# A change to a kernel

A Trainium2 kernel in Tile. Each change is traced through the code before it is run; then its result is given, and at the end why.

## The inputs

From the reference program:

~~~python
D_MODEL = 1024
BATCH = 1
SEQ = 256
DEPTH = 1
ATT_Q_HEADS = 8
ATT_KV_HEADS = 2
ATT_HEAD_DIM = 64
WINDOW = 128
ATT_BLOCK = 128
GLA_HEADS = 4
GLA_DK = 64
GLA_DV = 128
GLA_GATE_RANK = 16
GLA_GATE_NORMALIZER = 16.0
GLA_CHUNK = 64
N_EXPERTS = 32
TOP_K = 4
D_EXPERT = 1024
SWIGLU_LIMIT = 7.0
SWIGLU_ALPHA = 1.702
MOE_BLOCK = 128
NORM_EPS = 1e-6
ATT_WIDTH = ATT_Q_HEADS * ATT_HEAD_DIM
ATT_KV_WIDTH = ATT_KV_HEADS * ATT_HEAD_DIM
GLA_K_WIDTH = GLA_HEADS * GLA_DK
GLA_V_WIDTH = GLA_HEADS * GLA_DV
MIX_WIDTH = ATT_WIDTH + GLA_V_WIDTH
IN_SPLITS = (ATT_WIDTH, ATT_KV_WIDTH, ATT_KV_WIDTH, GLA_K_WIDTH, GLA_K_WIDTH, GLA_V_WIDTH, GLA_V_WIDTH, GLA_GATE_RANK)
IN_WIDTH = 2 * ATT_WIDTH + 2 * ATT_KV_WIDTH + 2 * GLA_K_WIDTH + 2 * GLA_V_WIDTH + GLA_GATE_RANK - ATT_WIDTH
D_FF = 2816
A_HEADS = 8
A_HEAD_DIM = 64
A_WIDTH = A_HEADS * A_HEAD_DIM
MOBA_BLOCK = 256
MOBA_TOPK = 3
Q_CHUNK = 64
G_GROUPS = 8
G_CHUNK = 128
G_WIDTH = 512
G_GROUP_DIM = G_WIDTH // G_GROUPS
def setup_inputs(seed=0):
    out = dict(first_inputs(seed))
    for name, value in second_inputs(seed + 1).items():
        if name != "x":
            out[name + "_2"] = value
    return out
def setup_inputs(seed=0):
    import zlib
    import numpy as np
    out = dict(_drawn_inputs(seed))
    spreads = {}
    factors = {'g_post_mix': 4.626,
     'g_post_ffn': 8.0,
     'g_gla_norm': 2.715,
     'sinks': 4.359,
     'b_router': 3.606,
     'b_mlp1': 7.807,
     'b_mlp2': 8.0,
     'ffn1_norm_2': 2.792,
     'mix_norm_2': 2.812,
     'gmlp_ln_g_2': 8.0,
     'gmlp_ln_b_2': 45.82,
     'gmlp_b_s_2': 3.798,
     'b_gate_2': 8.0,
     'ffn2_norm_2': 3.149}
    for name, (base, spread) in spreads.items():
        noise = np.random.default_rng([zlib.crc32(name.encode()), seed]).standard_normal(out[name].shape)
        drawn = base * np.exp(spread * noise) if base else spread * noise
        out[name] = __import__('jax').numpy.asarray(drawn.astype(out[name].dtype))
    for name, factor in factors.items():
        out[name] = (out[name] * factor).astype(out[name].dtype)
    return out
~~~

## The kernel

This version passes the check below. Parts that the changes do not touch are left out, as marked.

~~~python
from contextlib import ExitStack
import numpy as np
import concourse.bass as bass
import concourse.tile as tile
from concourse import mybir
from concourse.bass import ds
from concourse._compat import with_exitstack
F32 = mybir.dt.float32
F32R = mybir.dt.float32r
BF16 = mybir.dt.bfloat16
I32 = mybir.dt.int32
U32 = mybir.dt.uint32
AF = mybir.ActivationFunctionType
OP = mybir.AluOpType
AX = mybir.AxisListType
ET = mybir.EngineType
T = 256
D = 1024
KD = D // 128
NE = 32
CAP = 64
FF = 2816
NF = FF // 128
EPS = 1e-6
NEG = -3.0e38
GB = 2
NA = 4
NB = 2
NC = 4
ND = 2
IN2 = (6, 7, 8, 9, 0, 1, 2, 3, 4, 5)
@with_exitstack
def body(ctx: ExitStack, tc: tile.TileContext, I, out, dbg=None, n_experts=NE):
    nc = tc.nc
    dbg = dbg or {}
    def dump(name, ap):
        if name in dbg:
            nc.gpsimd.dma_start(dbg[name], ap)
    const = ctx.enter_context(tc.tile_pool(name="const", bufs=1))
    xpool = ctx.enter_context(tc.tile_pool(name="xres", bufs=2))
    ring = ctx.enter_context(tc.tile_pool(name="ring", bufs=1))
    rst = ctx.enter_context(ExitStack())
    mconst = rst.enter_context(tc.tile_pool(name="mconst", bufs=1))
    b13 = mconst.tile([128, 2 * D], BF16, name="b13")
    oh3 = mconst.tile([128, NE], BF16, name="oh3")
    b2 = mconst.tile([32, D], F32, name="b2")
    psA = ctx.enter_context(tc.tile_pool(name="psA", bufs=4, space=bass.MemoryType.PSUM))
    psW = ctx.enter_context(tc.tile_pool(name="psW", bufs=4, space=bass.MemoryType.PSUM))
    ctx.enter_context(tc.manual_schedule())
    def acc(name):
        return psA.tile([128, 512], F32, name=name, tag="acc")
    def wps(name):
        return psW.tile([128, 512], F32, name=name, tag="w")
    chunks = []
    state = {"loaded": 0}
    slots = [(ring, "chunk", NA, 10 ** 9)] * NA
    slot_of = {}
    tiles = {}
    where = {}
    def add(key, *parts):
        where[key] = len(chunks)
        chunks.append(parts)
    def load_more():
        while state["loaded"] < len(chunks) and slots:
            i = state["loaded"]
            s = slots.pop(0)
            if i >= s[3]:
                continue
            t = s[0].tile([128, 2048], F32, name="chunk", tag=s[1], bufs=s[2])
            tiles[i] = t
            slot_of[i] = s
            for view, src in chunks[i]:
                nc.sync.dma_start(view(t), src)
            state["loaded"] += 1
    def raw(key):
        return tiles[where[key]]
    def done(key):
        slots.append(slot_of[where[key]])
        load_more()
    def more_slots(stack, name, n, limit, side="left"):
        pool = stack.enter_context(tc.tile_pool(name=name, bufs=1, side=side))
        slots.extend([(pool, name, n, limit)] * n)
        load_more()
    def flat(n):
        return lambda t: t[:, :n]
    def cols(nk, n):
        return lambda t: t[:, :nk * n].rearrange("p (k n) -> p k n", n=n)
    def by_k(w, c0, n):
        return w[:, c0:c0 + n].rearrange("(k p) n -> p k n", p=128)
# ... lines 90 to 95 left out
    for key in seq:
# ... lines 97 to 110 left out
    def add_ffn(n):
        g, u, d = (I[f"ffn{n}_w_{s}_2"][0] for s in ("gate", "up", "down"))
        for p in range(NF // 2):
            add(("g", n, p), (cols(KD, 256), by_k(g, p * 256, 256)))
            add(("u", n, p), (cols(KD, 256), by_k(u, p * 256, 256)))
            add(("d", n, p), (cols(2, 1024), d[p * 256:(p + 1) * 256, :].rearrange("(f p) d -> p f d", p=128)))
# ... lines 117 to 128 left out
    x_tok = xpool.tile([128, 2, D], F32, name="x_tok", tag="x")
    nc.sync.dma_start(x_tok, I["x"][0].rearrange("(a p) d -> p a d", p=128))
    vecs = const.tile([128, 128], F32, name="vecs")
# ... lines 132 to 137 left out
        src = I[name] if len(I[name].shape) == 1 else I[name][0]
        nc.scalar.dma_start(vecs[r:r + n, :], src.rearrange("(c p) -> c p", p=128))
        r += n
    cvec = const.tile([32, 128], F32, name="cvec")
# ... lines 142 to 144 left out
    def bcast(name, n, src):
        t = const.tile([128, n], F32, name=name)
        nc.scalar.dma_start(t, bass.AP(tensor=src.tensor, offset=src.offset, ap=[[0, 128], [1, n]]))
        return t
# ... lines 149 to 151 left out
    w_ga = const.tile([128, KD, 16], F32, name="w_ga")
    nc.scalar.dma_start(w_ga, w_in[:, 2304:2320].rearrange("(k p) n -> p k n", p=128))
    w_up = const.tile([32, 256], F32, name="w_up")
# ... lines 155 to 157 left out
    w_rt = const.tile([128, KD, NE], F32, name="w_rt")
    nc.scalar.dma_start(w_rt, I["w_router"][0].rearrange("(k p) n -> p k n", p=128))
    ident = const.tile([128, 128], F32, name="ident")
    ones = const.tile([128, 128], F32, name="ones")
    avg = const.tile([128, 128], F32, name="avg")
    upper = const.tile([128, 128], F32, name="upper")
    strict = const.tile([128, 128], F32, name="strict")
    ublk = const.tile([128, 128], F32, name="ublk")
# ... lines 166 to 168 left out
    nc.gpsimd.affine_select(ident, ones, pat, OP.is_equal, 0.0, base=0, channel_multiplier=-1)
    nc.gpsimd.affine_select(upper, ones, pat, OP.is_ge, 0.0, base=0, channel_multiplier=-1)
    nc.gpsimd.affine_select(strict, ones, pat, OP.is_gt, 0.0, base=0, channel_multiplier=-1)
    nc.vector.tensor_copy(ublk, upper)
    nc.vector.memset(ublk[0:64, 64:128], 0.0)
    over32 = const.tile([128, 1], F32, name="over32")
    nc.vector.memset(over32, 1.0 / 32.0)
    fold = const.tile([128, NE], F32, name="fold")
    for q in range(4):
        nc.vector.tensor_copy(fold[32 * q:32 * q + 32, :], ident[0:32, 0:32])
    ublk_i = const.tile([128, 128], I32, name="ublk_i")
    nc.vector.tensor_copy(ublk_i, ublk)
    zero = const.tile([128, 128], F32, name="zero")
    nc.vector.memset(zero, 0.0)
    mask1 = const.tile([128, 384], F32, name="mask1")
    mask2 = const.tile([128, 384], F32, name="mask2")
# ... lines 185 to 192 left out
    def iota(name, n, base, mult=0):
        t = const.tile([128, n], F32, name=name)
        nc.gpsimd.iota(t, pattern=[[1, n]], base=base, channel_multiplier=mult,
                       allow_small_or_imprecise_dtypes=True)
        return t
# ... lines 198 to 200 left out
    tokid = const.tile([128, 2], F32, name="tokid")
    nc.gpsimd.iota(tokid, pattern=[[128, 2]], base=0, channel_multiplier=1, allow_small_or_imprecise_dtypes=True)
    def transpose(dst, src):
        nc.tensor.transpose(dst, src, ident)
    def split(pool, src, shape, name, tag, bufs, hi_view=None):
        hi = pool.tile(shape, F32R, name=name + "h", tag=tag + "h", bufs=bufs)
        lo = pool.tile(shape, F32R, name=name + "l", tag=tag + "l", bufs=bufs)
        nc.scalar.activation(hi, src, AF.Copy)
        nc.vector.tensor_tensor(lo, src, hi.bitcast(F32), op=OP.subtract)
        return hi, lo
    def mm3(ps, wl, xl, nk, first=True, k0=0):
        (wh, wo), (xh, xo) = wl, xl
        for k in range(nk):
            for a, b in ((wh(k), xh[:, k0 + k, :]), (wh(k), xo[:, k0 + k, :]), (wo(k), xh[:, k0 + k, :])):
                nc.tensor.matmul(ps, a, b, start=first, stop=False, skip_group_check=True)
                first = False
    def rsqrt(pool, v, n, name):
        h = pool.tile([128, n], I32, name=name + "h", tag=name + "h", bufs=1)
        y = pool.tile([128, n], F32, name=name, tag=name, bufs=2)
        a = pool.tile([128, n], F32, name=name + "a", tag=name + "a", bufs=1)
        nc.vector.tensor_scalar(h, v.bitcast(I32), 1, None, op0=OP.arith_shift_right)
        nc.vector.tensor_scalar(y.bitcast(I32), h, -1.0, 1597463007.0, op0=OP.mult, op1=OP.add)
        for _ in range(3):
            nc.vector.tensor_tensor(a, y, y, op=OP.mult)
            nc.vector.scalar_tensor_tensor(a, a, -0.5, v, op0=OP.mult, op1=OP.mult)
            nc.vector.scalar_tensor_tensor(y, a, 1.5, y, op0=OP.add, op1=OP.mult)
        return y
    class Rstd:
        def __init__(self, pool, ps):
            self.pool, self.ps = pool, ps
            self.p = None
        def add(self, c, square):
            if self.p is None:
                self.p = self.ps("st")
            g = c % 4
            nc.tensor.matmul(self.p[32 * g:32 * g + 32, :T], avg[:, 0:32], square, start=(c < 4), stop=(c >= 4),
                             tile_position=(0, 32 * g), skip_group_check=True)
        def tokens(self):
            pool = self.pool
            part = pool.tile([128, T], F32, name="part", tag="part", bufs=1)
            nc.vector.tensor_copy(part, self.p[:, :T])
            q = self.ps("st2")
            for b in range(2):
                nc.tensor.matmul(q[:, b:b + 1], part[:, b * 128:(b + 1) * 128], over32[:, 0:1], start=(b == 0),
                                 stop=(b == 1), skip_group_check=True)
            v = pool.tile([128, 2], F32, name="var", tag="var", bufs=1)
            nc.vector.tensor_scalar(v, q[:, 0:2], EPS, None, op0=OP.add)
            self.y = rsqrt(pool, v, 2, "rsq")
            return self.y
        def rows(self):
            u = self.ps("st3")
            for b in range(2):
                nc.tensor.matmul(u[:, b * 128:(b + 1) * 128], self.y[:, b:b + 1].to_broadcast([128, 128]), ident,
                                 start=(b == 0), stop=(b == 1), skip_group_check=True)
            return u[:, :T]
    def gain_split(pool, x, gain):
        hi = pool.tile([128, KD, T], F32R, name="nhi", tag="nhi", bufs=1)
        lo = pool.tile([128, KD, T], F32R, name="nlo", tag="nlo", bufs=1)
        for c in range(KD):
            nc.scalar.activation(hi[:, c, :], x[:, c, :], AF.Copy, scale=gain(c))
            nc.vector.scalar_tensor_tensor(lo[:, c, :], x[:, c, :], gain(c), hi[:, c, :].bitcast(F32),
                                           op0=OP.mult, op1=OP.subtract)
        return hi, lo
    def rstd_of(pool, x):
        sq = pool.tile([128, KD, T], F32, name="sq", tag="sq", bufs=1)
        st = Rstd(pool, acc)
        for c in range(KD):
            if c % 2 == 0:
                nc.scalar.activation(sq[:, c:c + 2, :], x[:, c:c + 2, :], AF.Square)
            st.add(c, sq[:, c, :])
        st.tokens()
        rs = pool.tile([128, T], F32, name="rs", tag="rs", bufs=2)
        nc.vector.tensor_copy(rs, st.rows())
        return rs
    def down3(banks, w, xh, xl, first):
        wh, wl = w
        for c in range(KD):
            o = banks[c // 2][:, (c % 2) * 256:(c % 2) * 256 + 256]
            cs = slice(c * 128, (c + 1) * 128)
            f = first and c % 2 == 0
            for a, b in ((wh[:, cs], xh), (wh[:, cs], xl), (wl[:, cs], xh)):
                nc.tensor.matmul(o, a, b, start=f, stop=False, skip_group_check=True)
                f = False
    def rows2(units, key):
        units.plan(key, lambda t: t[:, 0:1024], False)
        units.plan(key, lambda t: t[:, 1024:2048], True)
    class Attention:
        def __init__(self, pool, qT, kT, v_tok, v_col, mask, sink, hi, lo):
            self.pool, self.qT, self.kT, self.v, self.v_col = pool, qT, kT, v_tok, v_col
            self.mask, self.sink, self.hi, self.lo = mask, sink, hi, lo
            self.S, self.PT = {}, {}
        def scores(self, i):
# ... lines 293 to 300 left out
            S = self.S[i] = pool.tile([128, 2, 384], F32, name="S", tag="S", bufs=2)
            st = pool.tile([128, 5, 2, 2], F32, name="attst", tag="attst", bufs=2)
# ... lines 303 to 324 left out
        def values(self, i):
            S = self.S.pop(i)
            PT = self.pool.tile([128, 2, 3, 128], F32, name="PT", tag="PT", bufs=1)
# ... lines 328 to 345 left out
    class Units:
        def __init__(self, pool, bufs, ahead):
            self.pool, self.bufs, self.ahead = pool, bufs, ahead
            self.items, self.got, self.next = [], {}, 0
        def plan(self, key, view, last, spec=None):
            self.items.append((key, view, last, spec))
        def emit_to(self, n):
            while self.next < min(n, len(self.items)):
                key, view, last, spec = self.items[self.next]
                src = view(raw(key))
                hi = self.pool.tile([128, 1024], F32R, name="uh", tag="uh", bufs=self.bufs)
                lo = self.pool.tile([128, 1024], F32R, name="ul", tag="ul", bufs=self.bufs)
# ... lines 358 to 364 left out
        def get(self, i):
            self.emit_to(i + 1 + self.ahead)
            return self.got.pop(i)
    def wview(n):
        return lambda w: (lambda k: w[:, k * n:(k + 1) * n])
    def pair(u, n=128, off=0):
        h, l = u
        return (lambda k: h[:, k * n + off:k * n + off + 128], lambda k: l[:, k * n + off:k * n + off + 128])
    modT = const.tile([128, 48], F32, name="modT")
    vT = const.tile([128, 128], F32, name="vT")
    gs = const.tile([128, 4, 8], F32, name="gs")
    lbias = const.tile([128, NE], F32, name="lbias")
    xT = xpool.tile([128, KD, T], F32, name="xT", tag="x")
    def whole(j):
        return lambda t: t.rearrange("p (k n) -> p k n", n=256)[:, :, j * 128:(j + 1) * 128]
    def twice(j):
        return lambda t: t.rearrange("p (k n) -> p k n", n=256)[:, :, j * 64:(j + 1) * 64][:, :, None, :] \
            .to_broadcast([128, KD, 2, 64])
    def k128(t):
        return t.rearrange("p (k n) -> p k n", n=128)
    def k264(t):
        return t.rearrange("p (k s n) -> p k s n", s=2, n=64)
    with ExitStack() as ph:
        P = ph.enter_context(tc.tile_pool(name="pre", bufs=1, side="right"))
        mixh = P.tile([128, 8, T], F32R, name="mixh")
        mixl = P.tile([128, 8, T], F32R, name="mixl")
# ... lines 391 to 393 left out
        Y = S0.enter_context(tc.tile_pool(name="h1", bufs=1, side="right"))
        h1h = Y.tile([128, KD, T], F32R, name="h1h")
        h1l = Y.tile([128, KD, T], F32R, name="h1l")
        E = S2.enter_context(tc.tile_pool(name="early", bufs=1, side="right"))
        more_slots(S2, "ring0", 4, KD, side="right")
        sq = E.tile([128, KD, T], F32, name="sq")
# ... lines 400 to 403 left out
        cT = P.tile([128, 8], F32, name="cT")
        nc.vector.tensor_copy(cT, p[:, 128:136])
        ce = P.tile([128, 8], F32, name="ce")
        nc.scalar.activation(ce, cT, AF.Sigmoid)
        cpad = P.tile([128, KD, 32], F32, name="cpad")
# ... lines 409 to 418 left out
        modp = {}
        def modulate(i, ks):
            if 0 in ks:
                modp[i] = acc("modp")
            p = modp[i]
            for k in ks:
                w = raw(("ada", i, k))
                for g in range(4):
                    nc.tensor.matmul(p[32 * g:32 * g + 32, :], cpad[:, k, :], w[:, g * 512:(g + 1) * 512],
                                     start=(k == 0), stop=(k == KD - 1), tile_position=(0, 32 * g))
                done(("ada", i, k))
        def modulated(i):
            ms = P.tile([128, 512], F32, name="ms", tag="ms", bufs=1)
            nc.vector.tensor_copy(ms, modp.pop(i))
            pt = acc("modt")
            for b in range(4):
                transpose(pt[:, b * 128:(b + 1) * 128], ms[:, b * 128:(b + 1) * 128])
            r0 = row["b_ada"] + 16 * i
            nc.vector.tensor_tensor(modT[:, 16 * i:16 * i + 16].rearrange("p (g b) -> p b g", g=4),
                                    pt.rearrange("p (b g r) -> p b g r", b=4, g=4)[:, :, :, 0],
                                    vT[:, r0:r0 + 16].rearrange("p (g b) -> p b g", g=4), op=OP.add)
# ... lines 440 to 456 left out
        for c in range(KD + 1):
            if c < KD:
                t = ts[c] = E.tile([128, T], F32, name="nt", tag="nt", bufs=3)
# ... lines 460 to 464 left out
        Z = S0.enter_context(tc.tile_pool(name="att", bufs=1, side="right"))
        Y = S1.enter_context(tc.tile_pool(name="proj", bufs=1, side="right"))
        U = Units(Y, 3, 2)
# ... lines 468 to 476 left out
        qT = P.tile([128, 4, T], F32, name="qT", tag="qT")
        kT = P.tile([128, 2, T], F32, name="kT", tag="kT")
        gqT = P.tile([128, 2, T], F32, name="gqT", tag="gqT")
        gkT = P.tile([128, 2, T], F32, name="gkT", tag="gkT")
        av = P.tile([128, 2, 128], F32, name="av", tag="av")
        gv = P.tile([128, 2, 512], F32, name="gv", tag="gv")
        sgT = P.tile([128, 4, T], F32, name="sgT", tag="sgT")
        A = Attention(Z, qT, lambda i: kT[:, i // 2, :], av, lambda h: 64 * (h // 4), mask1, sink_b,
                      mixh[:, 0:4, :], mixl[:, 0:4, :])
        def to_tok(src, dst):
            pt = wps("tt")
            for b in range(2):
                transpose(pt[:, b * 128:(b + 1) * 128], src[:, b * 128:(b + 1) * 128])
            nc.vector.tensor_copy(dst, pt[:, :256].rearrange("p (b c) -> p b c", b=2))
        def logit_shift():
            p = wps("lb")
            for k in range(KD):
                nc.tensor.matmul(p[:, 0:NE], modT[:, 24 + k:25 + k].to_broadcast([128, 128]), w_rt[:, k, :],
                                 start=(k == 0), stop=(k == KD - 1))
            nc.vector.tensor_tensor(lbias, p[:, 0:NE], rout_b, op=OP.add)
        def first_biases():
            for n in range(0, 2 * D, 512):
                ns = slice(n, n + 512)
                b1 = Y.tile([32, 512], F32, name="b1", tag="b1", bufs=2)
# ... lines 501 to 503 left out
                for q in (1, 2):
                    bp = Y.tile([32, 512], BF16, name="bp", tag="bp", bufs=2)
# ... lines 506 to 514 left out
        bT = Z.tile([128, 8, 64], F32, name="bT")
        gl = Z.tile([128, 512], F32, name="gl")
        qs, ks, kd, qe = (Z.tile([128, 2, T], F32, name=n) for n in ("qs", "ks", "kd", "qe"))
        dec = Z.tile([128, 8], F32, name="dec")
        AT = Z.tile([128, 4, 2, 128], F32, name="AT")
        nc.gpsimd.memset(AT, 0.0)
        kdt = Z.tile([128, 2, 2, 128], F32, name="kdt")
        sts = Z.tile([128, 3, 2, 256], F32, name="sts")
        nc.gpsimd.memset(sts, 0.0)
        o_sb = Z.tile([128, 2, 4, 128], F32, name="o_sb")
        ss = Z.tile([128, 8], F32, name="ss")
        wgh, wgl = split(Y, w_ga, [128, KD, 16], "wga", "wga", 1)
        def gla_gate():
            pg = wps("gap")
            mm3(pg[0:16, :T], (lambda k: wgh[:, k, :], lambda k: wgl[:, k, :]), (h1h, h1l), KD)
            gaT = P.tile([32, T], F32, name="gaT")
# ... lines 531 to 536 left out
            ge = Z.tile([128, 512], F32, name="ge", tag="gexp", bufs=2)
# ... lines 538 to 542 left out
        def gla_sums():
            pb = wps("bp")
            for j in range(2):
                for b in range(2):
                    nc.tensor.matmul(pb[:, j * 256 + b * 128:j * 256 + (b + 1) * 128],
                                     gl[:, b * 256 + j * 128:b * 256 + (j + 1) * 128], ublk,
                                     start=(j == 0 and b == 0), stop=False, skip_group_check=True)
            nc.vector.tensor_copy(bT, pb.rearrange("p (n t) -> p n t", t=64))
            dump("bT", bT)
            nc.scalar.activation(dec, bT[:, :, 63], AF.Exp)
        def gla_scale():
            def g64(t):
                return t.rearrange("p j (n t) -> p (j n) t", t=64)
            mid = bT[:, :, 31:32].to_broadcast([128, 8, 64])
            last = bT[:, :, 63:64].to_broadcast([128, 8, 64])
            for dst, src, a, b in ((qs, gqT, bT, mid), (ks, gkT, mid, bT), (kd, gkT, last, bT), (qe, gqT, bT, None)):
                t = Z.tile([128, 8, 64], F32, name="gexp", tag="gexp", bufs=2)
# ... lines 560 to 598 left out
        def gla_out(b):
# ... lines 600 to 611 left out
            scr = Z.tile([128, 4, 128], F32, name="scr", tag="gexp", bufs=2)
            nc.scalar.activation(scr, po.rearrange("p (h v) -> p h v", h=4), AF.Square, scale=128.0 ** -0.5)
            nc.vector.tensor_reduce(ss[:, b * 4:b * 4 + 4], scr, axis=AX.X, op=OP.add)
        def gla_norm():
            nc.vector.tensor_scalar(ss, ss, EPS, None, op0=OP.add)
            r = rsqrt(Z, ss, 8, "gr")
            for b in range(2):
                for h in range(4):
                    nc.vector.scalar_tensor_tensor(o_sb[:, b, h, :], o_sb[:, b, h, :], r[:, b * 4 + h:b * 4 + h + 1],
                                                   glan_b, op0=OP.mult, op1=OP.mult)
        def gla_end(h):
            pt = wps("ot")
            for b in range(2):
                transpose(pt[:, b * 128:(b + 1) * 128], o_sb[:, b, h, :])
            of = Z.tile([128, T], F32, name="of", tag="of", bufs=2)
            nc.vector.scalar_tensor_tensor(of, pt[:, :T], 0.5, sgT[:, h, :], op0=OP.mult, op1=OP.mult)
            nc.scalar.activation(mixh[:, 4 + h, :], of, AF.Copy)
            nc.vector.tensor_tensor(mixl[:, 4 + h, :], of, mixh[:, 4 + h, :].bitcast(F32), op=OP.subtract)
        def pieces(*f):
            def run():
                for g in f:
                    g()
            return run
        def m(i, *ks):
            return lambda: modulate(i, ks)
        after = {
# ... lines 638 to 651 left out
        for u in range(19):
# ... lines 653 to 658 left out
            elif u == 6 or 11 <= u < 15:
                tmp = Y.tile([128, T], F32, name="vtmp", tag="vtmp", bufs=2)
# ... lines 661 to 676 left out
        Y = S3.enter_context(tc.tile_pool(name="wout", bufs=1, side="right"))
# ... lines 678 to 682 left out
        U = Units(Y, 2, 1)
# ... lines 684 to 694 left out
    with ExitStack() as ph:
        P = ph.enter_context(tc.tile_pool(name="moe", bufs=1, side="right"))
        RS = ph.enter_context(ExitStack())
        R = RS.enter_context(tc.tile_pool(name="route", bufs=1, side="right"))
        more_slots(rst, "ringc", NC, state["moe_end"])
        hth = P.tile([128, 2, D], F32R, name="hth")
        htl = P.tile([128, 2, D], F32R, name="htl")
        q1 = P.tile([128, 2, NE], F32, name="q1")
        gt2 = P.tile([128, 2, NE, 2], F32, name="gt2")
        nit = P.tile([128, NE], I32, name="nit")
        def select(qsl, n, tag="sel", bufs=2):
            sel = P.tile([128, 2, n, CAP], F32R, name="sel", tag=tag, bufs=bufs)
            for b in range(2):
                nc.vector.tensor_tensor(sel[:, b, 0:n, :], slot1[:, None, :].to_broadcast([128, n, CAP]),
                                        qsl(b).to_broadcast([128, n, CAP]), op=OP.is_equal)
            return sel
        def gather(sel, n, tag="xg", bufs=2):
            xg = P.tile([128, KD, n * CAP], F32, name="xg", tag=tag, bufs=bufs)
            w = n * CAP
            for c in range(0, KD, 2):
                p = wps("xgp")
                f = True
                for a in range(2):
                    for b in range(2):
                        for h in (hth, htl):
                            nc.tensor.matmul(p[:, a * w:(a + 1) * w], h[:, b, (c + a) * 128:(c + a + 1) * 128],
                                             sel[:, b, 0:n, :], start=f, stop=False, skip_group_check=True)
                            f = False
                for a in range(2):
                    nc.scalar.activation(xg[:, c + a, 0:w], p[:, a * w:(a + 1) * w], AF.Identity,
                                         bias=modT[:, 24 + c + a:25 + c + a])
            return xg
        def group_select(gi):
            e0 = gi * GB
            n = min(GB, n_experts - e0)
            return select(lambda b: q1[:, b, e0:e0 + n][:, :, None], n)
        def group(gi):
            sel = group_select(gi)
            return sel, gather(sel, min(GB, n_experts - gi * GB))
        ysq = R.tile([128, KD, T], F32, name="ysq")
        yg = R.tile([128, KD, T], F32, name="yg")
# ... lines 736 to 745 left out
        x1 = xpool.tile([128, KD, T], F32, name="x1", tag="x")
# ... lines 747 to 760 left out
        lpart = R.tile([128, T], F32, name="lpart")
# ... lines 762 to 767 left out
        rt = R.tile([128, 2, NE], F32, name="rt")
# ... lines 769 to 778 left out
        v8 = R.tile([128, 2, 8], F32, name="v8")
        i8 = R.tile([128, 2, 8], U32, name="i8")
        if8 = R.tile([128, 2, 8], F32, name="if8")
# ... lines 782 to 786 left out
        oh = R.tile([128, 2, 4, NE], F32, name="oh")
        M = R.tile([128, 2, NE], F32, name="M")
# ... lines 789 to 799 left out
        ex = R.tile([128, 2, 4], F32, name="ex")
        es = R.tile([128, 2, 2], F32, name="esum")
# ... lines 802 to 811 left out
        cur = sel0, gather(sel0, min(GB, n_experts))
        og = R.tile([128, 2, 4, NE], F32, name="og")
# ... lines 814 to 820 left out
        ni = R.tile([128, 2, NE], F32, name="ni")
# ... lines 822 to 826 left out
        gd = R.tile([128, 2, NE], F32, name="gd")
        gT = P.tile([32, T], F32, name="gT")
# ... lines 829 to 836 left out
        o_ps = [acc("moe_o") for _ in range(4)]
        def o_view(c):
            return o_ps[c // 2][:, (c % 2) * 256:(c % 2) * 256 + 256]
        def slots_of(e, sel, j, tg, sg):
            pm = wps("pm")
            for b in range(2):
                for c in range(2):
                    nc.tensor.matmul(pm[64 * c:64 * c + 64, 0:2], sel[:, b, j, :].bitcast(F32), gt2[:, b, e, :],
                                     start=(b == 0), stop=(b == 1), skip_group_check=True)
            nc.vector.tensor_copy(tg, pm[:, 0:2])
            if sg is not None:
                nc.vector.tensor_scalar(sg, iota_t, pm[:, 0:1], None, op0=OP.is_equal)
        def up_start(e):
            us = [wps("u0"), wps("u1")]
            for r in range(2):
                for c in range(2):
                    nc.tensor.matmul(us[r][64 * c:64 * c + 64, :], oh3[:, e:e + 1].to_broadcast([128, CAP]),
                                     b13[:, (2 * r + c) * 512:(2 * r + c + 1) * 512], start=True, stop=False,
                                     skip_group_check=True)
            return us
        def up_k(us, e, k, xg, j):
            w = raw(("m1", e, k))
            for r in range(2):
                for c in range(2):
                    nc.tensor.matmul(us[r][64 * c:64 * c + 64, :], xg[:, k, j * CAP:(j + 1) * CAP],
                                     w[:, (2 * r + c) * 512:(2 * r + c + 1) * 512], start=False,
                                     stop=(k == KD - 1), skip_group_check=True)
        def up(e, *xs):
            us = [up_start(e) for _ in xs]
            for k in range(KD):
                for u, (xg, j) in zip(us, xs):
                    up_k(u, e, k, xg, j)
            return us
        def glu(us):
            a_sb = P.tile([128, 2, 256], F32, name="a_sb", tag="a_sb", bufs=2)
            for r in range(2):
                uv = us[r].rearrange("p (f s) -> p f s", s=2)
                g = P.tile([128, 256], F32, name="g", tag="g", bufs=2)
                s = P.tile([128, 256], F32, name="s", tag="s", bufs=2)
                l = P.tile([128, 256], F32, name="l", tag="l", bufs=2)
                nc.vector.tensor_scalar(g, uv[:, :, 0], 7.0, None, op0=OP.min)
                nc.scalar.activation(s, g, AF.Sigmoid, scale=1.702)
                nc.vector.tensor_scalar(l, uv[:, :, 1], -7.0, 7.0, op0=OP.max, op1=OP.min)
                nc.vector.tensor_tensor(g, g, s, op=OP.mult)
                nc.vector.scalar_tensor_tensor(a_sb[:, r, :], l, 1.0, g, op0=OP.add, op1=OP.mult)
            return a_sb
        def turn(a_sb, aT):
            pt = wps("apt")
            for r in range(2):
                for h in range(2):
                    transpose(pt[:, (2 * r + h) * 128:(2 * r + h + 1) * 128], a_sb[:, r, h * 128:(h + 1) * 128])
                nc.scalar.activation(aT[:, r * 256:(r + 1) * 256], pt[:, r * 256:(r + 1) * 256], AF.Copy)
        def down(e, *xs):
            yps = [wps("yp") for _ in xs]
            for fb in range(8):
                w = raw(("m2", e, fb // 2))
                r, c, h = fb // 4, (fb // 2) % 2, fb % 2
                for yp, (aT, _, _) in zip(yps, xs):
                    for dh in range(2):
                        nc.tensor.matmul(yp[64 * dh:64 * dh + 64, :],
                                         aT[:, (2 * r + h) * 128 + c * 64:(2 * r + h) * 128 + (c + 1) * 64],
                                         w[:, (fb % 2) * 1024 + dh * 512:(fb % 2) * 1024 + (dh + 1) * 512],
                                         start=(fb == 0), stop=(fb == 7), skip_group_check=True)
            for yp, (_, tg, sg) in zip(yps, xs):
                yh = P.tile([128, 512], F32R, name="yh", tag="yh", bufs=1)
                yl = P.tile([128, 512], F32R, name="yl", tag="yl", bufs=1)
                nc.scalar.activation(yh, yp, AF.Copy, scale=tg[:, 1:2])
                nc.vector.scalar_tensor_tensor(yl, yp, tg[:, 1:2], yh.bitcast(F32), op0=OP.mult, op1=OP.subtract)
                for dd in range(4):
                    for dh in range(2):
                        p = slice(64 * dh, 64 * dh + 64)
                        for y in (yh, yl):
                            nc.tensor.matmul(o_view(dh * 4 + dd), y[p, dd * 128:(dd + 1) * 128], sg[p, :],
                                             start=False, stop=False, skip_group_check=True)
        NX = T // CAP - 1
        tgx = P.tile([128, NX * 2], F32, name="tgx")
        aTx = P.tile([128, NX * 512], F32, name="aTx")
        def next_slots(e, tg):
            nc.vector.tensor_scalar(q1[:, :, e:e + 1], q1[:, :, e:e + 1], -float(CAP), None, op0=OP.add)
            sel = select(lambda b: q1[:, b, e:e + 1][:, :, None], 1, "sel1", 1)
            slots_of(e, sel, 0, tg, None)
            return gather(sel, 1, "xg1", 1)
        def rows_of(tg):
            sg = P.tile([128, T], F32R, name="sg1", tag="sg1", bufs=1)
            nc.vector.tensor_scalar(sg, iota_t, tg[:, 0:1], None, op0=OP.is_equal)
            return sg
        ng = -(-n_experts // GB)
        for gi in range(ng):
            nxt = None
            for j in range(min(GB, n_experts - gi * GB)):
# ... lines 927 to 929 left out
                tg = P.tile([128, 2], F32, name="tg", tag="tg", bufs=2)
                sg = P.tile([128, T], F32R, name="sg", tag="sg", bufs=2)
                aT = P.tile([128, 512], F32, name="aT", tag="aT", bufs=2)
                slots_of(e, cur[0], j, tg, sg)
                more = nc.values_load(nit[0:1, e:e + 1], min_val=0, max_val=NX)
                with tc.If(more > 0) as cmp:
                    x1g = next_slots(e, tgx[:, 0:2])
                    us, vs = up(e, (cur[1], j), (x1g, 0))
                    a_sb, a1 = glu(us), glu(vs)
                    turn(a_sb, aT)
                    turn(a1, aTx[:, 0:512])
                    with tc.If(more > 1):
                        with tc.For_i(1, more, 1) as it:
                            a1 = glu(up(e, (next_slots(e, tgx[:, ds(it * 2, 2)]), 0))[0])
                            aT1 = P.tile([128, 512], F32, name="aT1", tag="aT1", bufs=1)
                            turn(a1, aT1)
                            nc.vector.tensor_copy(aTx[:, ds(it * 512, 512)], aT1)
                with cmp.Else():
                    turn(glu(up(e, (cur[1], j))[0]), aT)
                if e == 0:
                    for c in range(KD):
                        nc.tensor.matmul(o_view(c), b2[:, c * 128:(c + 1) * 128], gT, start=(c % 2 == 0), stop=False,
                                         skip_group_check=True)
                for k in range(KD):
                    done(("m1", e, k))
                with tc.If(more > 0) as cmp:
                    down(e, (aT, tg, sg), (aTx[:, 0:512], tgx[:, 0:2], rows_of(tgx[:, 0:2])))
                    with tc.If(more > 1):
                        with tc.For_i(1, more, 1) as it:
                            tg1 = P.tile([128, 2], F32, name="tg1", tag="tg1", bufs=1)
                            aT1 = P.tile([128, 512], F32, name="aT1", tag="aT1", bufs=1)
                            nc.vector.tensor_copy(tg1, tgx[:, ds(it * 2, 2)])
                            nc.vector.tensor_copy(aT1, aTx[:, ds(it * 512, 512)])
                            down(e, (aT1, tg1, rows_of(tg1)))
                with cmp.Else():
                    down(e, (aT, tg, sg))
                for k in range(4):
                    done(("m2", e, k))
            cur = nxt
        rst.close()
        E = ph.enter_context(tc.tile_pool(name="moe_end", bufs=1, side="right"))
        osq = E.tile([128, KD, T], F32, name="osq")
        og = E.tile([128, KD, T], F32, name="og2")
# ... lines 973 to 981 left out
        x2 = xpool.tile([128, KD, T], F32, name="x2", tag="x")
# ... lines 983 to 987 left out
    with ExitStack() as ph:
        P = ph.enter_context(tc.tile_pool(name="blk2", bufs=1, side="right"))
        U = Units(P, 5, 3)
        def halves(key):
            U.plan(key, whole(0), False, k128)
            U.plan(key, whole(1), True, k128)
        def rows2(key):
            U.plan(key, lambda t: t[:, 0:1024], False)
            U.plan(key, lambda t: t[:, 1024:2048], True)
        order = {}
        def reg(name):
            order[name] = len(U.items)
# ... lines 1000 to 1016 left out
        def ffn(n, x, gain, seq, x_out):
# ... lines 1018 to 1020 left out
            for kind, f in seq:
                if kind == "gu":
# ... lines 1023 to 1027 left out
                    gu = P.tile([128, 2, T], F32, name="gu", tag="gu", bufs=2)
                    s = P.tile([128, T], F32, name="fs", tag="fs", bufs=2)
# ... lines 1030 to 1064 left out
        def vcol(name):
            return lambda c: vT[:, row[name] + c:row[name] + c + 1]
        x3 = xpool.tile([128, KD, T], F32, name="x3", tag="x")
# ... lines 1068 to 1070 left out
        with ExitStack() as mx:
            Q = mx.enter_context(tc.tile_pool(name="mix2", bufs=1, side="right"))
            ath = Q.tile([128, 4, T], F32R, name="ath")
            atl = Q.tile([128, 4, T], F32R, name="atl")
            gmh = Q.tile([128, 4, T], F32R, name="gmh")
            gml = Q.tile([128, 4, T], F32R, name="gml")
            gts = Q.tile([128, 16, T], F32, name="gts")
            hb = Q.tile([128, 16], F32, name="hb")
            nc.vector.tensor_scalar(hb, vT[:, row["b_gate_2"]:row["b_gate_2"] + 16], 0.5, None, op0=OP.mult)
            m2 = mx.enter_context(ExitStack())
            W = m2.enter_context(tc.tile_pool(name="mix2a", bufs=1, side="right"))
            q2 = W.tile([128, 4, T], F32, name="q2")
            k2 = W.tile([128, 4, T], F32, name="k2")
            v2 = W.tile([128, 2, 512], F32, name="v2")
            m3 = m2.enter_context(ExitStack())
            W3 = m3.enter_context(tc.tile_pool(name="mix2b", bufs=1, side="right"))
            lng = W3.tile([128, 512], F32, name="lng")
            lnb = W3.tile([128, 512], F32, name="lnb")
            for t, s in ((lng, I["gmlp_ln_g_2"]), (lnb, I["gmlp_ln_b_2"])):
                nc.gpsimd.dma_start(t, bass.AP(tensor=s.tensor, offset=s.offset, ap=[[0, 128], [1, 512]]))
            bs = W3.tile([32, 128], F32, name="bs")
            nc.vector.memset(bs, 0.0)
            nc.gpsimd.dma_start(bs[0:8, :], I["gmlp_b_s_2"][0])
            ug = W3.tile([128, 4, T], F32, name="ug")
            vg = W3.tile([128, 2, 512], F32, name="vg")
            def gelu(dst, z):
                t = W3.tile([128, T], F32, name="ge1", tag="ge1", bufs=2)
                nc.scalar.activation(t, z, AF.Square)
                nc.vector.tensor_scalar(t, t, 0.044715, 1.0, op0=OP.mult, op1=OP.add)
                nc.vector.tensor_tensor(t, t, z, op=OP.mult)
                nc.scalar.activation(t, t, AF.Tanh, scale=0.7978845608028654)
                nc.vector.tensor_scalar(t, t, 0.5, 0.5, op0=OP.mult, op1=OP.add)
                nc.vector.tensor_tensor(dst, t, z, op=OP.mult)
            def to_tok2(src, dst):
                pt = wps("tt2")
                for b in range(2):
                    transpose(pt[:, b * 128:(b + 1) * 128], src[:, b * 128:(b + 1) * 128])
                nc.vector.tensor_copy(dst, pt[:, :256].rearrange("p (b c) -> p b c", b=2))
            tr = []
            rs = None
            for j in IN2:
                for a in range(2):
# ... lines 1113 to 1119 left out
                    elif kind == 2:
                        tmp = W3.tile([128, T], F32, name="vt2", tag="vt2", bufs=2)
                        nc.vector.tensor_tensor(tmp, ps[:, :T], rs, op=OP.mult)
                        tr.append((tmp, v2[:, :, i * 128:(i + 1) * 128]))
                    else:
                        z = W3.tile([128, T], F32, name="z", tag="z", bufs=2)
# ... lines 1126 to 1128 left out
                        else:
                            tmp = W3.tile([128, T], F32, name="vt2", tag="vt2", bufs=2)
# ... lines 1131 to 1136 left out
                if j == IN2[0]:
                    wsT = P.tile([128, 2, 8, 128], F32, name="wsT", tag="sq", bufs=1)
                    ws, wT = wsT[:, 0], wsT[:, 1]
                    nc.gpsimd.dma_start(ws, I["gmlp_w_s_2"][0].rearrange("g i j -> i g j"))
                if j == IN2[5]:
# ... lines 1142 to 1147 left out
                    bn = W3.tile([128, 2, 6], F32, name="bn")
                    mv = W3.tile([128, 2, 2], F32, name="mv")
# ... lines 1150 to 1152 left out
                    var = W3.tile([128, 2], F32, name="lvar")
# ... lines 1154 to 1162 left out
            for i in range(4):
# ... lines 1164 to 1173 left out
                t = W3.tile([128, T], F32, name="gmt", tag="gmt", bufs=2)
# ... lines 1175 to 1179 left out
            W3 = m2.enter_context(tc.tile_pool(name="mix2c", bufs=1, side="right"))
            A = Attention(W3, q2, lambda i: k2[:, i, :], v2, lambda h: 64 * h, mask2, None, ath, atl)
# ... lines 1182 to 1195 left out
            W = mx.enter_context(tc.tile_pool(name="mix2d", bufs=1, side="right"))
            mgh = W.tile([128, KD, T], F32R, name="mgh")
            mgl = W.tile([128, KD, T], F32R, name="mgl")
# ... lines 1199 to 1216 left out
            x4 = xpool.tile([128, KD, T], F32, name="x4", tag="x")
# ... lines 1218 to 1224 left out
        x5 = xpool.tile([128, KD, T], F32, name="x5", tag="x")
        ffn(2, x4, vcol("ffn2_norm_2"), seq2, x5)
        dump("x5T", x5)
        sq = P.tile([128, KD, T], F32, name="sqf", tag="sq", bufs=1)
# ... lines 1229 to 1231 left out
        for c in range(KD):
# ... lines 1233 to 1235 left out
            t = P.tile([128, T], F32, name="nt", tag="nt", bufs=2)
# ... lines 1237 to 1240 left out
        o_tok = P.tile([128, 2, D], F32, name="o_tok", tag="sq", bufs=1)
# ... lines 1242 to 1249 left out
_INS = ['x', 'c', 'w_ada', 'b_ada', 'g_pre_mix', 'g_post_mix', 'g_pre_ffn', 'g_post_ffn', 'w_in', 'w_gla_gate_up',
# ... lines 1251 to 1254 left out
_OUTS = [((1, 256, 1024), 'float32')]
def kernel(**inputs):
# ... lines 1257 to 1260 left out
    for name in _INS:
        a = np.ascontiguousarray(inputs[name])
        arrays[f"in_{name}_dram"] = a
        args[name] = nc.dram_tensor(f"in_{name}_dram", a.shape, mybir.dt.from_np(a.dtype), kind="ExternalInput").ap()
    shape, dtype = _OUTS[0]
    out = nc.dram_tensor("out_0_dram", shape, mybir.dt.from_np(np.dtype(dtype)), kind="ExternalOutput").ap()
# ... lines 1267 to 1271 left out
~~~

## The check

Each version is built for the chip and then run in the instruction-level simulator with its race detector on. The run must end, and the outputs must be finite and agree with the reference within bounds. A version can fail by a data race, a semaphore race, a deadlock, NaN or inf, wrong values, a read of memory that it has not written, or a refusal by the build. The simulator fills memory that was never written with NaN and refuses most reads of bytes that still belong to an earlier tile. Tile gives a tile its slot at its first write; tiles of one tag take their slots in the order in which the code first writes them, while other ready work may be reordered; a deadlock over slots is found when the kernel is built.

## Change 1, to the kernel above

~~~diff
--- before.py
+++ after.py
@@ -708,8 +708,9 @@
                 nc.vector.tensor_tensor(sel[:, b, 0:n, :], slot1[:, None, :].to_broadcast([128, n, CAP]),
                                         qsl(b).to_broadcast([128, n, CAP]), op=OP.is_equal)
             return sel
-        def gather(sel, n, tag="xg", bufs=2):
-            xg = P.tile([128, KD, n * CAP], F32, name="xg", tag=tag, bufs=bufs)
+        def gather(sel, n, xg=None):
+            if xg is None:
+                xg = P.tile([128, KD, n * CAP], F32, name="xg", tag="xg", bufs=2)
             w = n * CAP
             for c in range(0, KD, 2):
                 p = wps("xgp")
@@ -846,27 +847,18 @@
             nc.vector.tensor_copy(tg, pm[:, 0:2])
             if sg is not None:
                 nc.vector.tensor_scalar(sg, iota_t, pm[:, 0:1], None, op0=OP.is_equal)
-        def up_start(e):
-            us = [wps("u0"), wps("u1")]
+        def up_start(us, e):
             for r in range(2):
                 for c in range(2):
                     nc.tensor.matmul(us[r][64 * c:64 * c + 64, :], oh3[:, e:e + 1].to_broadcast([128, CAP]),
                                      b13[:, (2 * r + c) * 512:(2 * r + c + 1) * 512], start=True, stop=False,
                                      skip_group_check=True)
-            return us
-        def up_k(us, e, k, xg, j):
-            w = raw(("m1", e, k))
+        def up_k(us, w, k, xg, j):
             for r in range(2):
                 for c in range(2):
                     nc.tensor.matmul(us[r][64 * c:64 * c + 64, :], xg[:, k, j * CAP:(j + 1) * CAP],
                                      w[:, (2 * r + c) * 512:(2 * r + c + 1) * 512], start=False,
                                      stop=(k == KD - 1), skip_group_check=True)
-        def up(e, *xs):
-            us = [up_start(e) for _ in xs]
-            for k in range(KD):
-                for u, (xg, j) in zip(us, xs):
-                    up_k(u, e, k, xg, j)
-            return us
         def glu(us):
             a_sb = P.tile([128, 2, 256], F32, name="a_sb", tag="a_sb", bufs=2)
             for r in range(2):
@@ -886,40 +878,54 @@
                 for h in range(2):
                     transpose(pt[:, (2 * r + h) * 128:(2 * r + h + 1) * 128], a_sb[:, r, h * 128:(h + 1) * 128])
                 nc.scalar.activation(aT[:, r * 256:(r + 1) * 256], pt[:, r * 256:(r + 1) * 256], AF.Copy)
-        def down(e, *xs):
-            yps = [wps("yp") for _ in xs]
-            for fb in range(8):
-                w = raw(("m2", e, fb // 2))
-                r, c, h = fb // 4, (fb // 2) % 2, fb % 2
-                for yp, (aT, _, _) in zip(yps, xs):
-                    for dh in range(2):
-                        nc.tensor.matmul(yp[64 * dh:64 * dh + 64, :],
-                                         aT[:, (2 * r + h) * 128 + c * 64:(2 * r + h) * 128 + (c + 1) * 64],
-                                         w[:, (fb % 2) * 1024 + dh * 512:(fb % 2) * 1024 + (dh + 1) * 512],
-                                         start=(fb == 0), stop=(fb == 7), skip_group_check=True)
-            for yp, (_, tg, sg) in zip(yps, xs):
-                yh = P.tile([128, 512], F32R, name="yh", tag="yh", bufs=1)
-                yl = P.tile([128, 512], F32R, name="yl", tag="yl", bufs=1)
-                nc.scalar.activation(yh, yp, AF.Copy, scale=tg[:, 1:2])
-                nc.vector.scalar_tensor_tensor(yl, yp, tg[:, 1:2], yh.bitcast(F32), op0=OP.mult, op1=OP.subtract)
-                for dd in range(4):
-                    for dh in range(2):
-                        p = slice(64 * dh, 64 * dh + 64)
-                        for y in (yh, yl):
-                            nc.tensor.matmul(o_view(dh * 4 + dd), y[p, dd * 128:(dd + 1) * 128], sg[p, :],
-                                             start=False, stop=False, skip_group_check=True)
+        def down_q(yp, w, q, aT):
+            r, c = q // 2, q % 2
+            for h in range(2):
+                for dh in range(2):
+                    nc.tensor.matmul(yp[64 * dh:64 * dh + 64, :],
+                                     aT[:, (2 * r + h) * 128 + c * 64:(2 * r + h) * 128 + (c + 1) * 64],
+                                     w[:, h * 1024 + dh * 512:h * 1024 + (dh + 1) * 512],
+                                     start=(q + h == 0), stop=(q + h == 4), skip_group_check=True)
+        def spread(yp, tg, sg):
+            yh = P.tile([128, 512], F32R, name="yh", tag="yh", bufs=1)
+            yl = P.tile([128, 512], F32R, name="yl", tag="yl", bufs=1)
+            nc.scalar.activation(yh, yp, AF.Copy, scale=tg[:, 1:2])
+            nc.vector.scalar_tensor_tensor(yl, yp, tg[:, 1:2], yh.bitcast(F32), op0=OP.mult, op1=OP.subtract)
+            for dd in range(4):
+                for dh in range(2):
+                    p = slice(64 * dh, 64 * dh + 64)
+                    for y in (yh, yl):
+                        nc.tensor.matmul(o_view(dh * 4 + dd), y[p, dd * 128:(dd + 1) * 128], sg[p, :],
+                                         start=False, stop=False, skip_group_check=True)
         NX = T // CAP - 1
-        tgx = P.tile([128, NX * 2], F32, name="tgx")
-        aTx = P.tile([128, NX * 512], F32, name="aTx")
-        def next_slots(e, tg):
+        tgx = P.tile([128, 2], F32, name="tgx")
+        aTx = P.tile([128, 512], F32, name="aTx")
+        xgx = P.tile([128, KD, CAP], F32, name="xgx")
+        def next_slots(e):
             nc.vector.tensor_scalar(q1[:, :, e:e + 1], q1[:, :, e:e + 1], -float(CAP), None, op0=OP.add)
             sel = select(lambda b: q1[:, b, e:e + 1][:, :, None], 1, "sel1", 1)
-            slots_of(e, sel, 0, tg, None)
-            return gather(sel, 1, "xg1", 1)
+            slots_of(e, sel, 0, tgx, None)
+            gather(sel, 1, xgx)
         def rows_of(tg):
             sg = P.tile([128, T], F32R, name="sg1", tag="sg1", bufs=1)
             nc.vector.tensor_scalar(sg, iota_t, tg[:, 0:1], None, op0=OP.is_equal)
             return sg
+        def further(e):
+            next_slots(e)
+            us = [wps("u0"), wps("u1")]
+            up_start(us, e)
+            def load(key):
+                w = P.tile([128, 2048], F32, name="wx", tag="wx", bufs=1)
+                for view, src in chunks[where[key]]:
+                    nc.sync.dma_start(view(w), src)
+                return w
+            for k in range(KD):
+                up_k(us, load(("m1", e, k)), k, xgx, 0)
+            turn(glu(us), aTx)
+            yp = wps("yp")
+            for q in range(4):
+                down_q(yp, load(("m2", e, q)), q, aTx)
+            spread(yp, tgx, rows_of(tgx))
         ng = -(-n_experts // GB)
         for gi in range(ng):
             nxt = None
@@ -932,39 +938,45 @@
                 aT = P.tile([128, 512], F32, name="aT", tag="aT", bufs=2)
                 slots_of(e, cur[0], j, tg, sg)
                 more = nc.values_load(nit[0:1, e:e + 1], min_val=0, max_val=NX)
-                with tc.If(more > 0) as cmp:
-                    x1g = next_slots(e, tgx[:, 0:2])
-                    us, vs = up(e, (cur[1], j), (x1g, 0))
-                    a_sb, a1 = glu(us), glu(vs)
-                    turn(a_sb, aT)
-                    turn(a1, aTx[:, 0:512])
-                    with tc.If(more > 1):
-                        with tc.For_i(1, more, 1) as it:
-                            a1 = glu(up(e, (next_slots(e, tgx[:, ds(it * 2, 2)]), 0))[0])
-                            aT1 = P.tile([128, 512], F32, name="aT1", tag="aT1", bufs=1)
-                            turn(a1, aT1)
-                            nc.vector.tensor_copy(aTx[:, ds(it * 512, 512)], aT1)
-                with cmp.Else():
-                    turn(glu(up(e, (cur[1], j))[0]), aT)
+                with tc.If(more > 0):
+                    next_slots(e)
+                us = [wps("u0"), wps("u1")]
+                vs = [wps("v0"), wps("v1")]
+                up_start(us, e)
+                for h in range(2):
+                    ks = range(4 * h, 4 * h + 4)
+                    for k in ks:
+                        up_k(us, raw(("m1", e, k)), k, cur[1], j)
+                    if h:
+                        a_sb = glu(us)
+                    with tc.If(more > 0):
+                        if h == 0:
+                            up_start(vs, e)
+                        for k in ks:
+                            up_k(vs, raw(("m1", e, k)), k, xgx, 0)
+                        if h:
+                            turn(glu(vs), aTx)
+                    for k in ks:
+                        done(("m1", e, k))
+                turn(a_sb, aT)
                 if e == 0:
                     for c in range(KD):
                         nc.tensor.matmul(o_view(c), b2[:, c * 128:(c + 1) * 128], gT, start=(c % 2 == 0), stop=False,
                                          skip_group_check=True)
-                for k in range(KD):
-                    done(("m1", e, k))
-                with tc.If(more > 0) as cmp:
-                    down(e, (aT, tg, sg), (aTx[:, 0:512], tgx[:, 0:2], rows_of(tgx[:, 0:2])))
+                yp = wps("yp")
+                for q in range(4):
+                    down_q(yp, raw(("m2", e, q)), q, aT)
+                spread(yp, tg, sg)
+                with tc.If(more > 0):
+                    yp = wps("yp")
+                    for q in range(4):
+                        down_q(yp, raw(("m2", e, q)), q, aTx)
+                    spread(yp, tgx, rows_of(tgx))
                     with tc.If(more > 1):
-                        with tc.For_i(1, more, 1) as it:
-                            tg1 = P.tile([128, 2], F32, name="tg1", tag="tg1", bufs=1)
-                            aT1 = P.tile([128, 512], F32, name="aT1", tag="aT1", bufs=1)
-                            nc.vector.tensor_copy(tg1, tgx[:, ds(it * 2, 2)])
-                            nc.vector.tensor_copy(aT1, aTx[:, ds(it * 512, 512)])
-                            down(e, (aT1, tg1, rows_of(tg1)))
-                with cmp.Else():
-                    down(e, (aT, tg, sg))
-                for k in range(4):
-                    done(("m2", e, k))
+                        with tc.For_i(1, more, 1):
+                            further(e)
+                for q in range(4):
+                    done(("m2", e, q))
             cur = nxt
         rst.close()
         E = ph.enter_context(tc.tile_pool(name="moe_end", bufs=1, side="right"))
~~~

### Trace

1. Hunks in order.
- `gather` takes an optional destination `xg`. Only tag "xg" (bufs 2) stays, and tag "xg1" goes.
- `up_start(us, e)` and `up_k(us, w, k, xg, j)` receive their PSUM pair and the weight tile. `up` goes.
- `down` splits into `down_q` (one chunk per call) and `spread` (tags yh and yl, the o_ps banks).
- `tgx` shrinks to [128,2] and `aTx` to [128,512]. New `xgx` is [128,8,64].
- `next_slots(e)` writes tgx and xgx. New `further(e)` reloads all 12 chunks into tag "wx" (bufs 1) by `nc.sync`.
- The expert loop has five `If` regions per expert (one used as h=0, one as h=1) instead of If/Else pairs. `vs` in psW spans two of them. `done` for m1 comes in two groups of four.

2. `down_q` indices. Old: fb = 0..7, chunk fb//2, r=fb//4, c=(fb//2)%2, h=fb%2. New: fb = 2q+h.
- q=0: r=0, c=0, and w columns are 0 or 1024 plus dh*512.
- q=1: r=0, c=1. Old fb=2,3 gives r=0, c=1.
- q=3, h=1: r=1, c=1, aT start (2+1)*128+64=448, end 512. Old fb=7 gives the same.
- `start=(q + h == 0)` holds only for q=0, h=0. `stop=(q + h == 4)` holds only for q=3, h=1, since q=2, h=1 sums to 3.

The two dh writes at start go to partitions 0-63 and 64-127. These are different quadrants, so by the PSUM page of the Trainium skill neither clears the other's bits. The indices agree.

3. PSUM slots: can the 4 buffers of tag "w" block? Per expert, `slots_of` takes pm and its DVE reads free it. `next_slots` takes pm and four xgp in turn, each freed by DVE or ACT reads. Then `up_start(us, e)` makes u0 and u1 live (2). In the h=0 `If`, `up_start(vs, e)` makes v0 and v1 live (4). No `wps` write stands between there and `a_sb = glu(us)`, which reads u0 and u1 for the last time. Its inputs are the PE matmuls k=0..7 of us, all earlier in PE order. Next, `turn(glu(vs), aTx)` asks for apt, for which u0's slot is free. `turn(a_sb, aT)` then takes another slot. The count never exceeds 4 and no fifth is asked for while four are live.

Every access to vs is in a `more > 0` region.

4. Is vs complete and correctly accumulated? h=0: start=True bias for r=0,1 and c=0,1, then k=0..3 with start=False. h=1: k=4..7, stop at k=7. Between the two regions PE writes only u0 and u1, in other banks. Two live tiles never share a bank, so the bits of vs stay set. All 128 partitions and 512 columns are written before `glu(vs)`. Both regions test the same register `more`, so neither runs without the other.

5. Ring slots: is a chunk overwritten early? `done(("m1", e, k))` for k=0..3 stands after the h=0 region, and by then both us and vs have read `raw(("m1", e, k))`. The reload is traced after those reads and carries the write-after-read wait. For m2, `done` follows the last region, in which yp for aTx has read the chunks. `further` reads none of them. The order in which chunks return is k=0..7 then q=0..3, as before.

Every `raw` key must be loaded. m1 k=4..7 and then m2 are asked for after earlier `done` calls, with ring and ringc alone giving eight slots. Early m1 returns only bring loads forward. A sync DMA here waits for PE work that precedes it in program order.

6. `further`: trips for more=3 are it=1 and it=2. Before the loop q1 was lowered by 64 once. Trip 1 lowers it to -128 in total (slots 128..191) and trip 2 to -192. That covers CAP*4=256, and NX = 256//64-1 = 3 bounds `more`. For more=1 the inner `If` is skipped.

tgx, aTx and xgx are rewritten in the loop. The main `spread(yp, tgx, rows_of(tgx))` and its down_q calls have read the earlier values and stand before it. In a trip, tgx is written by `slots_of(e, sel, 0, tgx, None)` and then read by `spread`. One trip finishes with its own value, so an array over trips is no longer needed.

7. "wx" with bufs 1: `load` writes through `for view, src in chunks[where[key]]`, the same views and sources as the ring load. The filling of columns 0..2047 is that of the ring's own chunks, which `raw` consumers read in full. Trip k=0: the DMA writes wx and four matmuls read it. k=1: a new tile of the tag waits for those reads. The last, q=3, is read by down_q, and the first load of the next trip comes after the back edge, a full barrier with drain. Does the sync DMA queue form a cycle? Ring reloads before it wait for earlier PE reads, and the wx load for k+1 waits for PE matmuls on k, which wait for the wx load already issued. No cycle.

8. DMAs inside a conditional loop are new here: the old loops held only compute. Semaphores and their resets are generated, and the back edge drains before resetting. Ring prefetches in flight at loop entry depend only on earlier work, so they can finish. How the skipped path balances DMA counts is not printed. No printed line shows an imbalance, so the place remains a risk.

9. PSUM use in `further`: `pm` and the `xgp` tiles of `next_slots(e)` in turn, then u0, u1 (2), freed by `glu(us)`; apt, then yp. Earlier yp tiles end in `spread`. The maximum is two or three. fp32 weights and xgx are legal PE operands, as in the main path. yh is written by ACT as F32R and read by PE, as before.

10. Other tags. a_sb has bufs 2: the main a_sb stays live over `glu(vs)`, whose tile is the second. Its `turn` releases that one, and `turn(a_sb, aT)` releases the first. tags g, s and l have two buffers and are released within `glu`. yh and yl (bufs 1) have their PE reads ended before the next `spread` writes. sg1 (bufs 1) is written once per spread, after the previous spread's matmuls.

11. Is `xgx` written in full? `gather(sel, 1, xgx)`: w=64, c=0,2,4,6, a=0,1 fill rows 0..7, 64 columns each. p columns 0..127 are written by PE first. Readers `xgx[:, k, 0:64]` follow. aTx: `turn` fills columns 0..511. No unwritten byte is read.

12. The first contribution: for e=0 the o_ps banks get start=True from b2 before the first `spread`. This still holds, since the e==0 block stands ahead of `yp = wps("yp")`.

13. Names: body now rebinds `ks`, which also named a GLA tile, but `gla_scale` and its kin ran in the earlier phase. Line 927-929 is left out. Printed callers of `gather` pass only two arguments.

14. Space: aTx -4096, aT1 -2048, xg1 to xgx 0, tg1 about -128, wx +8192. Growth is about 2 KiB; the total cannot be formed from the printed lines.

15. Weighing: no fault is found. The riskiest new accesses are vs across two conditionals, closed by both testing `more > 0` and by glu(us) freeing slots before apt, and the wx DMAs in the loop, closed by the bufs=1 order and the drained back edge. What is left is a possible deadlock or semaphore trouble in conditional handling, and the small growth in space. The forecast is a pass.

Verdict before the run: it passes the check (chance of passing: 77 in 100).

### Result

The version passed the check.

## Why change 1 passed

A near version deadlocked:

~~~text
DeadlockException: Deadlock detected!
Tile pm_2109 (needed by I-2104, BassTileConditionalBlock from kernel.py::950) is waiting for a slot of tag 'w' of pool 'psW' (bufs=4); only 2 of that tag's slots are held (by u0_2080, u1_2081), but this control-flow block can't start until as many are free as its body uses.
If the tiles on a line above must be live at the same time, raise bufs= for their tag or give some of them another tag.
  line 1278, in kernel: with tile.TileContext(nc) as tc:
~~~

From that version to this one:

~~~diff
--- before.py
+++ after.py
@@ -939,4 +939,6 @@
                 slots_of(e, cur[0], j, tg, sg)
                 more = nc.values_load(nit[0:1, e:e + 1], min_val=0, max_val=NX)
+                with tc.If(more > 0):
+                    next_slots(e)
                 us = [wps("u0"), wps("u1")]
                 vs = [wps("v0"), wps("v1")]
@@ -950,5 +952,4 @@
                     with tc.If(more > 0):
                         if h == 0:
-                            next_slots(e)
                             up_start(vs, e)
                         for k in ks:
~~~

The likeliest place to break is the four slots of tag "w". The message states the deciding rule for the block it names: this control-flow block can't start until as many slots are free as its body uses.

In the near version, `next_slots(e)` stood in the `h == 0` block, after the bias matmuls had written u0 and u1. `glu(us)`, which lets them go, comes only in the second half. The message finds those two held, so two were free. The body wanted `pm` and the `xgp` tiles beside `v0` and `v1`. The exact number demanded is not printed, but it exceeded two, and the block waited for a release that lay behind it.

The passing version runs `next_slots(e)` in its own `with tc.If(more > 0):` before `up_start(us, e)` writes anything, so no u or v tile of this expert is held. The `h == 0` body then needs only v0 and v1, and two slots are free. The `h == 1` body adds only `apt`, after `a_sb = glu(us)` has read u0 and u1 for the last time. `further(e)` comes after both pairs have been read.

The trace in hindsight. The forecast was right. Step 3 decided it: at most four tiles live, with `next_slots` ahead of u0 and u1. It counted tile by tile and never asked what each block needs free at its start, so that part of the risk was closed by the right order without the rule. Step 9 likewise counted `further` without its block. One sentence of step 13 is false: "Printed callers of `gather` pass only two arguments"; `gather(sel, 1, xgx)` passes three, as step 11 itself quotes. Step 14 puts `tg1` at about 128 bytes, but a [128, 2] F32 tile has 8 bytes per partition before padding; the growth of about 2 KiB still stands. Step 8 left DMA counts on the skipped path open, and step 14 left the space total open; the pass settles both for the build and the simulator, and nothing about the chip.

To carry over. When PSUM tiles that a conditional block in Tile does not use are kept live across it, compare the slots free at the block's start with what its whole body uses of that tag beyond the tiles of its own that already hold slots, and not only the tiles live at each write.
